# A change to a kernel

A Trainium2 kernel in raw Bass. Each change is traced through the code before it is run; then its result is given, and at the end why.

## The inputs

From the reference program:

~~~python
D_MODEL = 1024
BATCH = 1
SEQ = 512
DEPTH = 2
CHUNK = 64
EPS = 1e-6
HEAD_DIM = 64
ATTN_WIDTH = D_MODEL // 2
ATTN_HEADS = ATTN_WIDTH // HEAD_DIM
ROPE_DIM = HEAD_DIM // 4
ROPE_THETA = 500000.0
IDX_HEADS = 4
IDX_DIM = 64
IDX_SCALE = (IDX_DIM ** -0.5) * (IDX_HEADS ** -0.5)
TOPK_MAX = 256
QBLOCK = 64
CONV_WIDTH = D_MODEL // 2
CONV_GROUPS = 8
CONV_K = 3
N_BRANCH = 2
MLP_HIDDEN = 4 * D_MODEL
PROJ_SIZES = (ATTN_WIDTH, ATTN_WIDTH, ATTN_WIDTH, IDX_HEADS * IDX_DIM, IDX_DIM, IDX_HEADS,
              CONV_WIDTH, CONV_WIDTH, CONV_WIDTH, N_BRANCH * D_MODEL)
IN_COLS = sum(PROJ_SIZES)
DEPTH_2 = 1
ATTN_WIDTH_2 = D_MODEL // 2
ATTN_HEAD_DIM = 64
N_ATTN_HEADS = ATTN_WIDTH_2 // ATTN_HEAD_DIM
MLSTM_WIDTH = D_MODEL - ATTN_WIDTH_2
N_MLSTM_HEADS = 4
MLSTM_HEAD_DIM = MLSTM_WIDTH // N_MLSTM_HEADS
MLSTM_CHUNK = 64
CONV_WIDTH_2 = 4
DILATED_PATTERNS = ((128, 1), (512, 4), (2048, 16))
ATTN_BLOCK = 128
ATTN_SCALE = ATTN_HEAD_DIM ** -0.5
N_MOD = 6
def setup_inputs(seed=0):
    out = dict(first_inputs(seed))
    for name, value in second_inputs(seed + 1).items():
        if name != "x":
            out[name + "_2"] = value
    return out
def setup_inputs(seed=0):
    import zlib
    import numpy as np
    out = dict(_drawn_inputs(seed))
    spreads = {}
    factors = {'g_mix_2': 5.21,
     'b_conv_2': 64.0,
     'b_igate_2': 64.0,
     'q_norm_g_2': 8.0,
     'k_norm_g_2': 8.0,
     'mlstm_norm_g_2': 22.047,
     'g_ffn_2': 11.193}
    for name, (base, spread) in spreads.items():
        noise = np.random.default_rng([zlib.crc32(name.encode()), seed]).standard_normal(out[name].shape)
        drawn = base * np.exp(spread * noise) if base else spread * noise
        out[name] = __import__('jax').numpy.asarray(drawn.astype(out[name].dtype))
    for name, factor in factors.items():
        out[name] = (out[name] * factor).astype(out[name].dtype)
    return out
~~~

## The kernel

This version passes the check below. Parts that the changes do not touch are left out, as marked.

~~~python
import numpy as np
from contextlib import ExitStack
import concourse.bass as bass
from concourse import mybir
F32 = mybir.dt.float32
F32R = mybir.dt.float32r
ALU = mybir.AluOpType
ACT = mybir.ActivationFunctionType
AX_X = mybir.AxisListType.X
P = 128
S = 512
D = 1024
KT = D // P
LAYERS = 2
HEADS, HD = 8, 64
# ... lines 16 to 20 left out
MH = 4
CHUNKS = 4
D_FF = 2816
FF_TILES = [8, 8, 6]
EPS = 1e-6
NEG = -1.0e30
# ... lines 27 to 38 stand in the diff
SECOND_BANKS = [t % 4 for t in range(T_OUT)] + [n % 2 for n in range(KT)] + [n % 4 for n in range(KT)]
SECOND_BANKS += [(t - T_FF) % 4 for t in range(T_FF, T_FF + 2 * (SECOND_BLOCKS - C_FF))]
BLOCKS = LAYERS * LAYER_BLOCKS + SECOND_BLOCKS
def feed_forward():
    plan, j, hid = [], C_FF, 0
    for nt in FF_TILES:
        for b in range(nt + 4):
            kind = "down" if b >= nt else "up" if b % 2 else "gate"
# ... lines 47 to 58 stand in the diff
    for t, b in enumerate(SECOND_BANKS):
        j = C_FF + (t - T_FF) // 2
        if t >= T_FF and j in FAST:
            tiles.append(None)
# ... lines 63 to 69 left out
BANK_USES, FAST_USES = bank_uses()
def first_tile(j):
    return 2 * j + 2 * min(max(j - B_YCONV, 0), 2) + 2 * min(max(j - B_YATT, 0), 2)
LAYER_TILES = first_tile(LAYER_BLOCKS)
LAYER_BANKS = LAYER_TILES // 4 + 2 * (CHUNKS - 1)
TRI = [0, 128, 384, 768, 1280]
TRT = [0, 512, 896, 1152, 1280]
ROPE_SLOT = [0, 1, 2, 4, 5, 6, 7, 8, 9, 10, 11]
ROPE_GROUPS = ((0, 3), (3, 7), (7, 11))
ROTARY = HD // 4
# ... lines 80 to 98 left out
def nth(layer, per_layer, k, step=1):
    return layer * (per_layer * step) + k * step + step
# ... lines 101 to 103 left out
    before = first_tile(B_MLP) // 4
# ... lines 105 to 108 left out
def two_blocks(nc, weights, ada, c_rows, consts, rope, tri_bias, mult_bias, tri_mask, layer_params, params, x_in, selectors, out):
    with ExitStack() as ctx:
        def sb(name, shape, dt=F32, scope=ctx):
            return scope.enter_context(nc.sbuf_tensor(name, shape, dt))
        sb("front", [P, (ROW - FIRST_FREE % ROW) // 4])
        x = sb("x", [P, KT, S])
        a_hi = sb("a_hi", [P, KT, S], F32R)
        a_lo = sb("a_lo", [P, KT, S], F32R)
        w_raw = sb("w_raw", [P, 2, BLK])
        w_hi = sb("w_hi", [P, 2, BLK], F32R)
# ... lines 119 to 126 left out
        xs = [sb(f"xs{i}", [P, 2, HK, HS], F32R, x_parts_4) for i in range(4)]
# ... lines 128 to 132 left out
        xs_raw = sb("xs_raw", [P, 4, 2, HK * HS])
# ... lines 134 to 139 left out
        seven.close()
        sb("region_4", [P, 2, S])
        nine = ExitStack()
        ws2_m = sb("ws2_m", [P, 2, HK * P], F32R, nine)
# ... lines 144 to 149 stand in the diff
        q = sb("q", [P, AT, S], F32, one)
        k = sb("k", [P, AT, S], F32, one)
        iqk = sb("iqk", [P, 3, S], F32, one)
        pr = sb("pr", [P, TRI[TT]], F32, one)
        pt = sb("pt", [P, TRT[TT]], F32, one)
        one.close()
        two = ExitStack()
        b_hi = sb("b_hi", [P, KT, S], F32R, two)
        b_lo = sb("b_lo", [P, KT, S], F32R, two)
# ... lines 159 to 164 stand in the diff
        five = ExitStack()
        ws = sb("ws", [P, 2, 2, HK * P], F32R, five)
        sums_ff = sb("sums", [P, 7, HS], F32, five)
        p1_ff = sb("p1_copy", [P, HS], F32, five)
# ... lines 169 to 171 left out
        xs2_m = sb("xs2_m", [P, 2, HK, HS], F32R, ten)
# ... lines 173 to 178 left out
        sp = sb("sp", [P, SP_N])
        mod = sb("mod", [P, 48])
# ... lines 181 to 188 left out
        qcol = sb("qcol", [P, 3, 32])
# ... lines 190 to 194 left out
        ps = [ctx.enter_context(nc.psum_tensor(f"ps{b}", [P, S], F32)) for b in range(8)]
        def sem(name):
            return ctx.enter_context(nc.semaphore(name))
# ... lines 198 to 206 left out
        w_hi_ready = sem("w_hi_ready")
        v_halves = sem("v_halves")
        w_lo_ready = sem("w_lo_ready")
        tile_done = sem("tile_done")
        bank_free = [sem(f"bank_free{b}") for b in range(4)]
# ... lines 212 to 254 left out
        h_hi = sem("h_hi")
        h_split = sem("h_split")
# ... lines 257 to 318 left out
        t_used = sem("t_used")
        t_raw = sem("t_raw")
# ... lines 321 to 326 stand in the diff
        s_split = sem("s_split")
        s1_split = sem("s1_split")
# ... lines 329 to 334 left out
        def wcols(t, slot, deep, kt, c0, n):
            return t[:, slot, :].rearrange("p (k c) -> p k c", k=deep)[:, kt, c0:c0 + n]
# ... lines 337 to 364 left out
        def rotary(r, e):
            group = [r < end for _, end in ROPE_GROUPS].index(True)
            at = ROTARY * (2 * (r - ROPE_GROUPS[group][0]) + e)
# ... lines 368 to 370 left out
        def other_half(r, e, half_):
            group = rope_of(r)
            at = ROTARY * (2 * (r - ROPE_GROUPS[group][0]) + e) + half_ * ROTARY // 2
# ... lines 374 to 377 left out
        def in_bank(b):
            return ps[b][:, :].rearrange("p (k c) -> p k c", k=HK)
        def by_depth(t):
            return t.rearrange("p (k c) -> p k c", k=HK)
# ... lines 382 to 392 stand in the diff
        p1_copy = [g_flat[:, 7 * HS:8 * HS], p1_ff[:, :]]
        result = [[t[:, 2 * u:2 * u + 2, :].rearrange("p a b -> p (a b)") for u in range(2)] for t in sums]
        first_sq = [ps[b][:, :] for b in (3, 4, 5, 7)] * 2
        def f32(ap):
            return ap.bitcast(F32)
        @block.sync
        def _(sync):
# ... lines 400 to 409 left out
            sync.dma_start(w_raw[:, 1, :], weights[1]).then_inc(w_loaded[1], 16)
            for dst, src in ((kc[:, :], consts), (cs_rope[:, :, :], rope), (bias[:, 0:P], tri_bias)):
                sync.dma_start(dst, src).then_inc(setup_loaded, 16)
# ... lines 413 to 424 left out
            for n in range(2, BLOCKS):
                sync.wait_ge(w_lo_ready, 4 * (n - 1))
                if n - 2 in FAST_BLOCKS:
                    sync.wait_ge(s_sum, 4 * FAST_BLOCKS.index(n - 2) + 8)
                sync.dma_start(w_raw[:, n % 2, :], weights[n]).then_inc(w_loaded[n % 2], 16)
# ... lines 430 to 438 left out
        def _(pool):
            def low_piece(s, e):
                piece = slice(e * BLK // 4, (e + 1) * BLK // 4)
                nc.gpsimd.tensor_tensor(w_lo[:, s, piece], w_raw[:, s, piece], f32(w_hi[:, s, piece]), ALU.subtract
                                        ).then_inc(w_lo_ready, 1)
# ... lines 444 to 446 left out
                    low_piece(s, e)
            def split(n, s):
# ... lines 449 to 454 stand in the diff
            def split_fast(n, k_):
                s = n % 2
                pool.wait_ge(w_hi_ready, n - 1)
# ... lines 458 to 460 left out
                site = FF if n >= LAYERS * LAYER_BLOCKS else MLP
                hi, lo = sum_parts[site][0]
                nc.gpsimd.tensor_tensor(lo, s1_raw[site], f32(hi), ALU.subtract).then_inc(s1_split, 1)
# ... lines 464 to 466 left out
            def x_sum_low(l, i):
                hi, lo = x_sums[MLP][i]
                pool.wait_ge(t_hi, nth(l, 4, T_ORDER.index(i)))
                nc.gpsimd.tensor_tensor(lo, x_sums_f32[MLP][i], f32(hi), ALU.subtract).then_inc(t_split, 1)
# ... lines 471 to 475 left out
            for n in range(2, BLOCKS):
# ... lines 477 to 483 left out
                if l < LAYERS and j in (B_MLP + 6, B_MLP + 7):
                    for i in T_ORDER[0:2] if j == B_MLP + 6 else T_ORDER[2:4]:
# ... lines 486 to 491 stand in the diff
        def _(pe):
            def low_parts(L, first):
                waited = set()
                def low(kt, deep=KT):
                    part = kt * 4 // deep
                    if part not in waited:
# ... lines 498 to 527 stand in the diff
                    low(kt)
                    pe.wait_ge(hi_ready, count(kt))
                    parts = [[wcols(w, s, KT, kt, u * P, P) for w in (w_hi, w_lo)] for u in range(2)]
# ... lines 531 to 538 left out
            def token_tiles(L, t, s, tokens, half, low, uses):
                for tt in tokens:
                    b = (t + tt) % 4
                    if half == 0:
                        pe.wait_ge(bank_free[b], nth(L, LAYER_BANKS, uses(t + tt)))
                    for kt in range(AT):
# ... lines 545 to 547 left out
                        wh, wl = (wcols(w, s, AT, kt, 0, 4 * P) for w in (w_hi, w_lo))
# ... lines 549 to 569 left out
            def scores(L, pair, part):
# ... lines 571 to 574 left out
                for i, e in SCORE_ORDER[part]:
                    rows = slice(HD * e, HD * e + HD)
# ... lines 577 to 598 left out
            def beside(L, s):
# ... lines 600 to 606 left out
                if LOGIT_SLOT <= s < LOGIT_SLOT + IDX_HEADS:
# ... lines 608 to 612 left out
                    for i, e in LOGIT_ORDER[part]:
                        rows = slice(HD * e, HD * e + HD)
# ... lines 615 to 622 left out
                if 0 <= pair < AT:
                    if part == 0 and pair == 0:
                        pe.wait_ge(roped[1], nth(L, 1, 0, 32 * AT))
                        pe.wait_ge(roped[2], nth(L, 1, 0, 32 * AT))
                        pe.wait_ge(logits_used, nth(L, IDX_HEADS, IDX_HEADS - 1))
                    if part < 2:
# ... lines 629 to 656 stand in the diff
                free(1)
                low_ready(1)
                part(ps[1][:, left], raw(0, 1), b21).then_inc(part_done, 1)
                pe.wait_ge(s_split, fast_nth(L, k_, 2, 1))
                moving_ready(1)
                part(ps[1][:, right], forms[1], moving[1]).then_inc(part_done, 1)
                free(2)
                pe.wait_ge(s1_split, fast_nth(L, k_, 1, 2))
                moving_ready(0)
                part(ps[2][:, left], forms[0], moving[0]).then_inc(part_done, 1)
                low_ready(2)
                moving_ready(2)
                part(ps[2][:, right], raw(1, 0), moving[2]).then_inc(part_done, 1)
                free(3)
                pe.wait_ge(s_split, fast_nth(L, k_, 2, 2))
                part(ps[3][:, left], forms[2], b22).then_inc(part_done, 1)
                low_ready(3)
                moving_ready(3)
                part(ps[3][:, right], raw(1, 1), moving[3]).then_inc(tile_done, 2)
# ... lines 676 to 678 left out
            with pe.Fori(0, LAYERS) as L:
                for j in range(B_MLP):
                    s, t = j % 2, first_tile(j)
                    low = low_parts(L, 4 * j)
                    if j == B_IK:
                        tile(L, t, s, KT, 0, a_hi, a_lo, low, m=HD + IDX_HEADS, tiles=2,
                             between=lambda: sum_squares(L, 0), at=7)
# ... lines 686 to 704 left out
                    else:
                        src = (b_hi, b_lo) if j >= B_MIX else (a_hi, a_lo)
# ... lines 707 to 782 left out
            def normed_ready(e):
                def ready(kt):
                    if kt == 5 - e:
                        shift_turn(e)
                    pe.wait_ge(xm_split, e * KT + kt + 1)
                return ready
            def plain_pair(s, low):
                for u in range(2):
                    pe.wait_ge(bank_free[u], nth(L, LAYER_BANKS, BANK_USES[u]))
                for kt in range(KT):
# ... lines 793 to 800 left out
                    parts = [[wcols(w, s, KT, kt, u * P, P) for w in (w_hi, w_lo)] for u in range(2)]
# ... lines 802 to 812 left out
            def plain_gates(s, low):
                for u in range(2):
                    pe.wait_ge(bank_free[u], nth(L, LAYER_BANKS, BANK_USES[T_FF + u]))
                for kt in range(KT):
# ... lines 817 to 822 left out
                    parts = [[wcols(w, s, KT, kt, u * P, P) for w in (w_hi, w_lo)] for u in range(2)]
# ... lines 824 to 858 left out
            def m_maxima(h):
                if h == 0:
                    pe.wait_ge(row_split, 1)
                if h < 2:
                    b = (3, 2)[h]
                    pe.wait_ge(bank_free[b], nth(L, LAYER_BANKS, SECOND_BANKS[:T_OUT].count(b)))
                else:
# ... lines 866 to 871 stand in the diff
                if j == 0:
                    plain_pair(s, low)
                    continue
                if j == 1:
                    for u in range(2):
                        pe.wait_ge(bank_free[t + u], nth(L, LAYER_BANKS, BANK_USES[t + u]))
                    tile_pair([ps[t + u][:, :] for u in range(2)], s, (a_hi, a_lo), normed_ready(0), low)
                for u in range(2):
                    if C_VA <= j < C_IF or C_VM <= j < C_OG:
                        first = C_VA if j < C_IF else C_VM
# ... lines 882 to 888 stand in the diff
                        qk_sums(r)
                    for first in (AT + 1, 2 * AT + 1):
# ... lines 891 to 957 left out
            for n in range(4):
                pe.wait_ge(bank_free[n], nth(L, LAYER_BANKS, BANK_USES[T_OUT + KT + n]))
            tile_pair([ps[n][:, :] for n in range(4)], (C_OUT + 2) % 2, (a_hi, a_lo),
                      lambda kt: pe.wait_ge(m_split, kt + 1), lows[2], depth=AT)
            for n in range(4):
                t = T_OUT + KT + 4 + n
                pe.wait_ge(bank_free[n], nth(L, LAYER_BANKS, BANK_USES[t]))
# ... lines 965 to 971 stand in the diff
                    if j in FAST:
                        fast_block(L, FF, FAST.index(j), j, FAST_USES[j])
                        j += 1
                        continue
# ... lines 976 to 979 left out
                    if j == C_FF + 1:
                        for u in range(2):
                            pe.wait_ge(bank_free[2 + u], nth(L, LAYER_BANKS, BANK_USES[t + u]))
# ... lines 983 to 988 left out
                for b in range(4):
                    t = T_FF + 2 * (j - C_FF)
                    low = low_parts(L, 4 * j)
                    if b == 0:
# ... lines 993 to 1003 stand in the diff
        def _(act):
            def w_split(L, n, at=0):
                act.wait_ge(w_loaded[n % 2], nth(L, LAYER_BLOCKS // 2, at * 4 + n // 2, 16))
                nc.scalar.activation(w_hi[:, n % 2, :], w_raw[:, n % 2, :], ACT.Copy).then_inc(w_hi_ready, 1)
            def x_parts(n, gain, square_first=False):
                if square_first:
                    nc.scalar.activation(g[:, n % 2, :], x[:, n, :], ACT.Square).then_inc(x_sq, 1)
                nc.scalar.activation(a_hi[:, n, :], x[:, n, :], ACT.Copy, scale=gain).then_inc(x_hi, 1)
# ... lines 1012 to 1017 left out
            def exps(L, pair, part):
                for n, (i, e) in enumerate(MASK_ORDER[part]):
                    act.wait_ge(masked, nth(L, TT * HEADS, 2 * TT * pair + FIRST_MASKS * part + n))
                    row = probs[e][:, TRI[i]:TRI[i + 1]]
# ... lines 1022 to 1408 left out
            for h in range(MH + 2):
# ... lines 1410 to 1414 left out
                if h == MH:
                    m_sqrt(0, slice(0, 2))
                    act.wait_ge(tile_done, nth(L, LAYER_TILES, T_OUT + 3))
# ... lines 1418 to 1421 left out
            for h in range(2, MH):
                m_high(h)
                if h == 2:
                    act.wait_ge(tile_done, nth(L, LAYER_TILES, T_OUT + KT - 1))
                    w_split(L, C_OUT + 3)
            nc.scalar.activation(shift_parts[:, :, 0], mod[:, 3 * KT:4 * KT], ACT.Copy).then_inc(shift_hi, 1)
            for n in range(KT):
                act.wait_ge(tile_done, nth(L, LAYER_TILES, T_OUT + KT + n))
# ... lines 1430 to 1433 left out
                nc.scalar.activation(b_hi[:, n, :], x[:, n, :], ACT.Copy, scale=gs[:, KT + n:KT + n + 1]).then_inc(gate_hi, 1)
# ... lines 1435 to 1437 left out
            act.wait_ge(tile_done, nth(L, LAYER_TILES, T_FF + 1))
            w_split(L, C_FF + 2)
            def next_weights(j):
                f = j + 1
                if f not in FAST:
                    w_split(L, f)
                    if j in FAST:
# ... lines 1445 to 1450 stand in the diff
                    first_fast(f)
                    return
                late_parts(L, FF, FAST.index(f), f)
            def first_fast(f):
                act.wait_ge(h_ready, nth(L, 8 * CHUNKS, 1))
# ... lines 1456 to 1460 left out
                sum_high(L, FF, 0, 0)
                act.wait_ge(s_sum, fast_nth(L, 0, 4, 6))
                column_high(f, 1).then_inc(late_hi, 1)
# ... lines 1464 to 1469 stand in the diff
                act.wait_ge(tile_done, nth(L, LAYER_TILES, t + u))
                if j + 2 in FAST and u == (j not in FAST):
                    raw_copies(L, FAST.index(j + 2), j + 2)
                if j == C_FF:
                    act.wait_ge(gate_scaled, u + 1)
                    nc.scalar.activation(g[:, u, :], g[:, u, :], ACT.Silu, bias=shift_sum[:, u:u + 1]).then_inc(silu_done, 1)
                elif kind == "gate":
                    n = hid + b + u
                    if n >= 2:
                        act.wait_ge(h_ready, nth(L, 8 * CHUNKS, n - 2))
                    if j in FAST:
                        act.wait_ge(results_made, FAST.index(j) + 1)
                        nc.scalar.activation(g[:, 4 + u, :], result[FF][u], ACT.Silu, scale=(1.0, -1.0)[u]).then_inc(silu_done, 1)
                    else:
                        nc.scalar.activation(g[:, 4 + u, :], ps[SECOND_BANKS[t + u]][:, :], ACT.Silu).then_inc(silu_done, 1)
                        act.drain().then_inc(bank_free[SECOND_BANKS[t + u]], 1)
# ... lines 1486 to 1492 stand in the diff
                elif j in FAST:
                    p1_copy_out(L, FF, FAST.index(j))
                if j != FAST[0] - 1:
# ... lines 1496 to 1498 left out
        def _(dve):
            def tt(out_, a, b_, op):
                return nc.vector.tensor_tensor(out_, a, b_, op)
            def take(L, t, out_, scale):
                dve.wait_ge(tile_done, nth(L, LAYER_TILES, t))
# ... lines 1504 to 1985 left out
            for j in range(C_OUT):
                for u in range(2):
# ... lines 1988 to 1994 left out
                                qk_norm(first - AT - 1 + 2 * (t - first) + e)
                            dve.drain()
# ... lines 1997 to 2004 stand in the diff
                        tt(row_parts[F_ROW:F_ROW + MH, :], row_g, f32(row_parts[0:MH, :]), ALU.subtract
                           ).then_inc(row_split, 1)
# ... lines 2007 to 2132 left out
            def gate_low(n):
                dve.wait_ge(gate_hi, n + 1)
                nc.vector.scalar_tensor_tensor(b_lo[:, n, :], x[:, n, :], gs[:, KT + n:KT + n + 1], f32(b_hi[:, n, :]),
                                               ALU.mult, ALU.subtract).then_inc(gate_split, 1)
            shift_low(1)
            for n in range(KT):
                t = T_OUT + KT + n
                dve.wait_ge(tile_done, nth(L, LAYER_TILES, t))
# ... lines 2141 to 2149 left out
            modulated(KT, 1, 3 * KT)
            shift_taken(1)
            for u in range(2):
# ... lines 2153 to 2158 stand in the diff
                tt(apart, mod[:, shift + HK:shift + KT], mod[:, shift:shift + HK], ALU.subtract)
                for n in range(HK):
                    t1, t2, t3, t4 = (m[:, n, :] for m in x_sums_f32[FF])
                    near, far = cs_rope[:, 0, :], cs_rope[:, 1, :]
# ... lines 2163 to 2173 left out
                    if n == HK - 1:
                        for done in last:
                            done.then_inc(t_raw, 1)
                    dve.drain()
# ... lines 2178 to 2186 stand in the diff
                if j + 1 in FAST:
                    weight_sums(L, FF, FAST.index(j + 1), j + 1)
                if j == FAST[0] - 1:
                    x_sums_low(L, FF, 1)
                if j in FAST:
                    if kind == "up":
                        dve.wait_ge(silu_done, hid + b + 1)
# ... lines 2194 to 2205 stand in the diff
                    last_sums(L, FF, t)
                    dve.drain().then_inc(results_made, 1)
                if kind == "up":
                    for u in range(2):
# ... lines 2210 to 2214 left out
                        else:
                            dve.wait_ge(tile_done, nth(L, LAYER_TILES, t + u))
                            b_ = SECOND_BANKS[t + u]
                            tt(g[:, 6 + u, :], ps[b_][:, :], silu, ALU.mult).then_inc(bank_free[b_], 1)
# ... lines 2219 to 2235 stand in the diff
    ang = np.arange(S, dtype=np.float32)[:, None] * inv[None, :]
    c = np.zeros((P, 2, S), np.float32)
# ... lines 2238 to 2257 left out
def kernel(**inputs):
# ... lines 2259 to 2261 left out
    def blocks(w):
        depth, cols = w.shape
        wide = BLK * P // depth if depth in (512, 1024) else 256
        n = -(-cols // wide)
        full = np.zeros((max(depth, 512) if depth == 512 else 1024, n * wide), w.dtype)
        full[:depth, :cols] = w
        return full.reshape(-1, P, n, wide).transpose(2, 1, 0, 3).reshape(n, P, BLK)
    parts = []
    for l in range(LAYERS):
        w = a["w_in"][l]
        cut = np.split(w, np.cumsum([512, 512, 512, 256, 64, 4, 512, 512, 512, 1024]), axis=1)
        wq, wk, wv, wiq, wik, wiw, wb, wc, wh, wg0, wg1 = cut
# ... lines 2274 to 2277 left out
        parts += [blocks(wg1), blocks(a["w_conv_out"][l]), blocks(wg0), blocks(a["w_attn_out"][l]),
                  blocks(a["w_mix_out"][l])]
        for c in range(CHUNKS):
# ... lines 2281 to 2288 stand in the diff
    parts += [blocks(a["w_out_2"][0][:512]), blocks(a["w_out_2"][0][512:])]
    at = 0
# ... lines 2291 to 2297 stand in the diff
    def cols(vec):
        return vec.reshape(-1, P).T
    layer_params = np.stack([np.concatenate(
# ... lines 2301 to 2304 left out
    def rows4(vec, at=0):
# ... lines 2306 to 2308 left out
    params = np.concatenate(
        [cols(a["g_mix_2"][0]), cols(a["g_ffn_2"][0]), cols(a["norm_final"]), cols(a["b_conv_2"][0])]
        + [cols(a["w_conv_2"][0][t]) for t in range(4)]
        + [np.tile(a["q_norm_g_2"][0], 2)[:, None], np.tile(a["k_norm_g_2"][0], 2)[:, None],
# ... lines 2313 to 2319 left out
    arrays = {
# ... lines 2321 to 2329 left out
        "params": params,
        "x_in": a["x"][0].T,
# ... lines 2332 to 2338 stand in the diff
    r = run_bass_kernel_spmd(nc, [arrays], core_ids=[0])
    return np.ascontiguousarray(r.results[0]["out"].T)[None]
~~~

## The check

Each version is built for the chip and then run in the instruction-level simulator with its race detector on. The run must end, and the outputs must be finite and agree with the reference within bounds. A version can fail by a data race, a semaphore race, a deadlock, NaN or inf, wrong values, a read of memory that it has not written, or a refusal by the build. The simulator fills memory that was never written with NaN and refuses most reads of bytes that still belong to an earlier tile. The race detector takes semaphore waits and drains, with what follows from them, as order. Queue order serves between TensorE's matmuls and transposes, except in the row-tile case below; on another engine it does not order a compute instruction's write after an earlier compute instruction's read, whatever the distance. It also counts as data races, when nothing orders them, two engines on one PSUM bank and 32-partition quadrant, reads included; two matmuls from different row tiles of one tiling mode into one bank and quadrant; and two Pool instructions in which different Q7 cores both read or both write the same 16 partitions, the cores being counted from each operand's start partition. A wait on an engine's compute instruction covers its earlier compute instructions. Most reads of SBUF or PSUM bytes last written under another tensor's name are refused, padding included.

## Change 1, to the kernel above

~~~diff
--- before.py
+++ after.py
@@ -27,12 +27,14 @@
 OUTSIDE = -2.0e38
 TAKEN = -3.0e38
 BLK = 2048
-ROW, FIRST_FREE = 4 * S, 16512
+DMA_SCRATCH = 1024
+ROW, FIRST_FREE = 4 * S, DMA_SCRATCH + 128
 B_IQ, B_IK, B_Q, B_K, B_V, B_CONV, B_G1, B_YCONV, B_G0, B_YATT, B_MIX, B_MLP = 0, 1, 2, 4, 6, 8, 14, 18, 20, 24, 26, 30
 LAYER_BLOCKS = B_MLP + 8 * CHUNKS
 C_QA, C_KA, C_VA, C_IF, C_QM, C_KM, C_VM, C_OG, C_OUT, C_FF = 0, 2, 4, 6, 7, 9, 11, 13, 15, 19
 HEAD2_SLOTS = [t for t in range(2 * C_IF, 2 * C_OUT) if t != 2 * C_IF + 1]
-F_ROW = 32
+F_ROW, LOW_ROW = 32, 64
+IF_ROWS = LOW_ROW + F_ROW + MH
 SECOND_BLOCKS = C_FF + sum(n + 4 for n in FF_TILES)
 T_OUT = 2 * C_OUT
 T_FF = T_OUT + 2 * KT
@@ -47,12 +49,19 @@
             plan.append((j + b, kind, hid, b, nt))
         j, hid = j + nt + 4, hid + nt
     return plan
-FAST = [j for j, kind, *_ in feed_forward() if kind != "down" and j >= C_FF + 5]
+def fast_kind(j, kind, hid, b, nt):
+    if kind == "down":
+        return 0 < b - nt < (3 if nt == FF_TILES[-1] else 4)
+    return j >= C_FF + 5
+FIRST_DOWNS = [j for j, kind, hid, b, nt in feed_forward() if b == nt]
+FAST = [plan[0] for plan in feed_forward() if fast_kind(*plan)]
 UP = 4
 LAYER_FAST = UP * (CHUNKS - 1)
 FAST_BLOCKS = [l * LAYER_BLOCKS + B_MLP + 8 * c + b for l in range(LAYERS) for c in range(1, CHUNKS) for b in range(UP)]
 FAST_BLOCKS += [LAYERS * LAYER_BLOCKS + j for j in FAST]
 HK, HS = KT // 2, S // 2
+def h_slot(n, nt):
+    return n if n < nt // 2 else HK + n - nt // 2
 T_ORDER = (1, 0, 2, 3)
 def bank_uses():
     count, tiles, fast = [0] * 4, [], {}
@@ -144,6 +153,9 @@
         nine.close()
         mrows = sb("mrows", [F_ROW + MH, 2, S])
         kc = sb("kc", [P, K_N])
+        twelve = ExitStack()
+        late_raw = sb("late_raw", [P, HK * HS], F32, twelve)
+        twelve.close()
         rms = sb("rms", [P, S])
         mt = sb("mt", [P, S])
         one = ExitStack()
@@ -159,6 +171,10 @@
         two.close()
         one.enter_context(nc.sbuf_tensor("region_1", [P, 2 * KT * S], F32))
         ctx.enter_context(one)
+        thirteen = ExitStack()
+        hs = [sb(f"hs{i}", [P, 2, HK, HS], F32R, thirteen) for i in range(2)]
+        thirteen.close()
+        hs_raw = sb("hs_raw", [P, 2, 2, HK * HS])
         four = ExitStack()
         yc_all = sb("yc", [P, KT * S + 2 * TT * MH], F32, four)
         four.close()
@@ -321,6 +337,9 @@
         t_hi = sem("t_hi")
         t_split = sem("t_split")
         raw_copied = sem("raw_copied")
+        ht_raw = sem("ht_raw")
+        ht_hi = sem("ht_hi")
+        ht_split = sem("ht_split")
         s_sum = sem("s_sum")
         p1_used = sem("p1_used")
         s_hi = sem("s_hi")
@@ -382,11 +401,14 @@
         MLP, FF = 0, 1
         sum_parts = [[[by_depth(t[:, e, :]) for e in range(2)] for t in place]
                      for place in ((ws1_m, ws2_m, ws4_m), (ws[:, 0, :, :], ws[:, 1, :, :], ws4))]
-        x_sums = [[[t[:, e, :, :] for e in range(2)] for t in place] for place in ((xs[1], xs[2], xs2_m), xs)]
-        x_sums[MLP].append([m[:, 0:HK, HS:S] for m in (a_hi, a_lo)])
+        x_sums = [[[t[:, e, :, :] for e in range(2)] for t in place] for place in ((xs[1], xs[2], xs2_m), xs[0:3])]
+        for place in x_sums:
+            place.append([m[:, 0:HK, HS:S] for m in (a_hi, a_lo)])
+        h_sums = [[t[:, e, :, :] for e in range(2)] for t in (xs[3], *hs)] + [[m[:, 0:HK, HS:S] for m in (b_hi, b_lo)]]
+        h_sums_f32 = [t.rearrange("p (n t) -> p n t", n=HK) for t in (xs_raw[:, 3, 1, :], hs_raw[:, 0, 1, :], hs_raw[:, 1, 1, :], late_raw[:, :])]
         x_sums_f32 = [[t.rearrange("p (n t) -> p n t", n=HK) for t in place] for place in (
             (xs_raw[:, 1, 1, :], xs_raw[:, 2, 1, :], yc_all[:, 4 * S:6 * S], g[:, 2:4, :].rearrange("p a b -> p (a b)")),
-            [xs_raw[:, i, 1, :] for i in range(4)])]
+            [*(xs_raw[:, i, 1, :] for i in range(3)), late_raw[:, :]])]
         s1_raw = [by_depth(bias[:, P:P + HK * P]), by_depth(bias[:, 0:HK * P])]
         g_flat = g[:, 0:4, :].rearrange("p a b -> p (a b)")
         sums = [g_flat[:, 0:7 * HS].rearrange("p (a b) -> p a b", a=7), sums_ff[:, :, :]]
@@ -449,6 +471,10 @@
                 pool.wait_ge(w_hi_ready, n - 1)
                 for e in range(4):
                     low_piece(s, e)
+            def split_gates(n, s):
+                pool.wait_ge(w_hi_ready, n - 1)
+                raw, hi = (m[:, s, :].rearrange("p (k c) -> p k c", k=KT)[:, :, LOW_ROW:IF_ROWS] for m in (w_raw, w_hi))
+                nc.gpsimd.tensor_tensor(hi, raw, f32(hi), ALU.subtract).then_inc(w_lo_ready, 4)
             def low_quad(s, u, kh):
                 nc.gpsimd.tensor_tensor(quad(w_lo, s, u, kh), quad(w_raw, s, u, kh), f32(quad(w_hi, s, u, kh)), ALU.subtract
                                         ).then_inc(w_lo_ready, 1)
@@ -486,6 +512,8 @@
                         x_sum_low(l, i)
                 if n in FAST_BLOCKS:
                     split_fast(n, FAST_BLOCKS.index(n))
+                elif n == LAYERS * LAYER_BLOCKS + C_IF:
+                    split_gates(n, n % 2)
                 else:
                     split(n, n % 2)
         @block.tensor
@@ -498,30 +526,32 @@
                         waited.add(part)
                         pe.wait_ge(w_lo_ready, nth(L, 4 * LAYER_BLOCKS, first + part))
                 return low
-            def product(o, s, deep, depth, c0, m, hi, lo, low, tiles=1, between=None, at=5):
-                for kt in range(depth):
+            def product(o, s, deep, depth, c0, m, hi, lo, low, tiles=1, between=None, at=5, slots=None):
+                slots = slots or range(depth)
+                for kt in slots:
                     low(kt, deep)
                     if between is not None and kt == at:
                         between()
                     wh, wl = wcols(w_hi, s, deep, kt, c0, m), wcols(w_lo, s, deep, kt, c0, m)
-                    nc.tensor.matmul(o, wh, hi(kt), start=kt == 0, stop=False)
+                    nc.tensor.matmul(o, wh, hi(kt), start=kt == slots[0], stop=False)
                     nc.tensor.matmul(o, wh, lo(kt), start=False, stop=False)
-                    last = nc.tensor.matmul(o, wl, hi(kt), start=False, stop=kt == depth - 1)
+                    last = nc.tensor.matmul(o, wl, hi(kt), start=False, stop=kt == slots[-1])
                 last.then_inc(tile_done, tiles)
-            def tile(L, t, s, deep, c0, hi, lo, low, m=P, depth=None, uses=None, tiles=1, between=None, at=5):
+            def tile(L, t, s, deep, c0, hi, lo, low, m=P, depth=None, uses=None, tiles=1, between=None, at=5, slots=None):
                 pe.wait_ge(bank_free[t % 4], nth(L, LAYER_BANKS, t // 4 if uses is None else uses))
                 product(ps[t % 4][0:m, :], s, deep, depth or deep, c0, m,
-                        lambda kt: hi[:, kt, :], lambda kt: lo[:, kt, :], low, tiles, between, at)
-            def tile_pair(o, s, src, ready, low, depth=KT, deep=None):
-                for kt in range(depth):
-                    ready(kt)
+                        lambda kt: hi[:, kt, :], lambda kt: lo[:, kt, :], low, tiles, between, at, slots)
+            def tile_pair(o, s, src, ready, low, depth=KT, deep=None, slots=None):
+                slots = slots or range(depth)
+                for n, kt in enumerate(slots):
+                    ready(n)
                     low(kt, deep or depth)
                     for u in range(len(o)):
                         wh, wl = (wcols(w, s, deep or depth, kt, u * P, P) for w in (w_hi, w_lo))
-                        nc.tensor.matmul(o[u], wh, src[0][:, kt, :], start=kt == 0, stop=False)
+                        nc.tensor.matmul(o[u], wh, src[0][:, kt, :], start=n == 0, stop=False)
                         nc.tensor.matmul(o[u], wh, src[1][:, kt, :], start=False, stop=False)
-                        last = nc.tensor.matmul(o[u], wl, src[0][:, kt, :], start=False, stop=kt == depth - 1)
-                        if kt == depth - 1:
+                        last = nc.tensor.matmul(o[u], wl, src[0][:, kt, :], start=False, stop=n == depth - 1)
+                        if n == depth - 1:
                             last.then_inc(tile_done, 1)
             def high_first(o, s, hi_ready, lo_ready, count, low):
                 for kt in range(KT):
@@ -629,28 +659,28 @@
                         scores(L, pair, part)
                     else:
                         transposes(L, 2 * pair + part - 2)
-            def fast_block(L, site, k_, j, uses):
+            def fast_block(L, site, k_, j, uses, src=(a_hi, a_lo), moving=None, depth=HK, moving_ready=None):
                 s = j % 2
-                b11, b21, b22 = ([m[:, HK * kh:HK * (kh + 1), HS * th:HS * (th + 1)] for m in (a_hi, a_lo)]
+                b11, b21, b22 = ([m[:, HK * kh:HK * (kh + 1), HS * th:HS * (th + 1)] for m in src]
                                  for kh, th in ((0, 0), (1, 0), (1, 1)))
                 def raw(u, kh):
                     return [quad(w, s, u, kh) for w in (w_hi, w_lo)]
                 def part(o, form, moving):
                     (fh, fl), (mh, ml) = form, moving
-                    for kt in range(HK):
+                    for kt in range(depth):
                         nc.tensor.matmul(o, fh[:, kt, :], mh[:, kt, :], start=kt == 0, stop=False)
                         nc.tensor.matmul(o, fh[:, kt, :], ml[:, kt, :], start=False, stop=False)
-                        last = nc.tensor.matmul(o, fl[:, kt, :], mh[:, kt, :], start=False, stop=kt == HK - 1)
+                        last = nc.tensor.matmul(o, fl[:, kt, :], mh[:, kt, :], start=False, stop=kt == depth - 1)
                     return last
                 def low_ready(i):
                     pe.wait_ge(w_lo_ready, nth(L, 4 * LAYER_BLOCKS, 4 * j + i))
                 def free(b):
                     pe.wait_ge(bank_free[b], nth(L, LAYER_BANKS, uses[b]))
-                def moving_ready(i):
+                def x_sum_ready(i):
                     if k_ == 0:
                         pe.wait_ge(t_split, nth(L, 4, T_ORDER.index(i)))
                 left, right = slice(0, HS), slice(HS, S)
-                forms, moving = sum_parts[site], x_sums[site]
+                forms, moving, moving_ready = sum_parts[site], moving or x_sums[site], moving_ready or x_sum_ready
                 free(0)
                 low_ready(0)
                 part(ps[0][:, left], raw(0, 0), b11).then_inc(part_done, 1)
@@ -866,6 +896,14 @@
                     pe.wait_ge(m_gap, h)
                 nc.tensor.matmul(m_bank[h], sel_parts[:, h * P:(h + 1) * P], row_parts,
                                  start=True, stop=True).then_inc(m_bc, 1)
+            def gate_rows(t, s):
+                pe.wait_ge(bank_free[t % 4], nth(L, LAYER_BANKS, BANK_USES[t]))
+                pe.wait_ge(w_lo_ready, nth(L, 4 * LAYER_BLOCKS, 4 * C_IF + 3))
+                for kt in range(KT):
+                    for part in (a_hi, a_lo):
+                        last = nc.tensor.matmul(ps[t % 4][0:IF_ROWS, :], wcols(w_hi, s, KT, kt, 0, IF_ROWS), part[:, kt, :],
+                                                start=kt == 0 and part is a_hi, stop=kt == KT - 1 and part is a_lo)
+                last.then_inc(tile_done, 2)
             for j in range(C_OUT):
                 s, t = j % 2, 2 * j
                 low = low_parts(L, 4 * j)
@@ -882,7 +920,7 @@
                         token_tiles(L, 2 * first, s, (2 * u, 2 * u + 1), j - first, low, lambda n: BANK_USES[n])
                     elif j == C_IF:
                         if u == 0:
-                            tile(L, t, s, KT, 0, a_hi, a_lo, low, m=F_ROW + MH, tiles=2)
+                            gate_rows(t, s)
                     elif j > 1:
                         tile(L, t + u, s, KT, u * P, a_hi, a_lo, low)
                     for r in {3: (0, 1), 4: (2, 3)}.get(t + u, (t + u - 1,) if 5 <= t + u <= 8 else ()):
@@ -965,7 +1003,8 @@
                 product(ps[n][:, :], (C_OUT + 3) % 2, AT, AT, n * P, P, lambda kt: a_hi[:, kt, :], lambda kt: a_lo[:, kt, :],
                         lows[3])
             j, hid = C_FF, 0
-            for nt in FF_TILES:
+            for part_, nt in enumerate(FF_TILES):
+                slots = [h_slot(n, nt) for n in range(nt)]
                 for b in range(nt):
                     t = T_FF + 2 * (j - C_FF)
                     low = low_parts(L, 4 * j)
@@ -993,11 +1032,18 @@
                         for u in range(2):
                             pe.wait_ge(bank_free[SECOND_BANKS[t + u]], nth(L, LAYER_BANKS, BANK_USES[t + u]))
                         tile_pair([ps[SECOND_BANKS[t + u]][:, :] for u in range(2)], j % 2, (b_hi, b_lo),
-                                  lambda kt: pe.wait_ge(h_split, nth(L, 8 * CHUNKS, hid + kt)), low, depth=nt, deep=KT)
+                                  lambda kt: pe.wait_ge(h_split, nth(L, 8 * CHUNKS, hid + kt)), low, depth=nt, deep=KT,
+                                  slots=slots)
+                        j += 1
+                        continue
+                    if j in FAST:
+                        fast_block(L, FF, FAST.index(j), j, FAST_USES[j], (b_hi, b_lo), h_sums, nt // 2,
+                                   lambda i: pe.wait_ge(ht_split, 4 * part_ + T_ORDER.index(i) + 1))
                         j += 1
                         continue
                     for u in range(2):
-                        tile(L, SECOND_BANKS[t + u], j % 2, KT, u * P, b_hi, b_lo, low, depth=nt, uses=BANK_USES[t + u])
+                        tile(L, SECOND_BANKS[t + u], j % 2, KT, u * P, b_hi, b_lo, low, depth=nt, uses=BANK_USES[t + u],
+                             slots=slots)
                     j += 1
                 hid += nt
         @block.scalar
@@ -1445,6 +1491,9 @@
                         p1_copy_out(L, FF, FAST.index(j))
                     return
                 column_high(f, 0).then_inc(w_hi_ready, 1)
+                if j in FIRST_DOWNS:
+                    for i in T_ORDER[0:3]:
+                        h_sum_high(FIRST_DOWNS.index(j), i)
                 if j in FAST:
                     p1_copy_out(L, FF, FAST.index(j))
                 if f == FAST[0]:
@@ -1464,6 +1513,9 @@
                 x_sum_high(L, FF, 2)
                 sum_high(L, FF, 0, 2)
                 x_sum_high(L, FF, 3)
+            def h_sum_high(part_, i):
+                act.wait_ge(ht_raw, 4 * part_ + T_ORDER.index(i) + 1)
+                nc.scalar.activation(h_sums[i][0], h_sums_f32[i], ACT.Copy).then_inc(ht_hi, 1)
             def evict(j, u):
                 _, kind, hid, b, nt = feed_forward()[j - C_FF]
                 t = T_FF + 2 * (j - C_FF)
@@ -1486,7 +1538,9 @@
                 elif kind == "up":
                     n = hid + b - 1 + u
                     act.wait_ge(h_ready, nth(L, 8 * CHUNKS, n))
-                    nc.scalar.activation(b_hi[:, n - hid, :], g[:, 6 + u, :], ACT.Copy).then_inc(h_hi, 1)
+                    nc.scalar.activation(b_hi[:, h_slot(n - hid, nt), :], g[:, 6 + u, :], ACT.Copy).then_inc(h_hi, 1)
+                if j in FIRST_DOWNS and u == 1:
+                    h_sum_high(FIRST_DOWNS.index(j), T_ORDER[3])
             for j in range(C_FF, SECOND_BLOCKS):
                 if C_FF + 2 <= j < SECOND_BLOCKS - 1:
                     next_weights(j)
@@ -1997,8 +2051,11 @@
                     if j == C_IF:
                         dve.wait_ge(tile_done, nth(L, LAYER_TILES, t))
                         row, col, at = (row_b, SP_BF, F_ROW) if u else (row_a, SP_BI, 0)
-                        nc.vector.tensor_scalar(row, ps[(t - u) % 4][at:at + MH, :], sp[at:at + MH, col:col + 1], None,
-                                                ALU.add).then_inc(bank_free[(t - u + 1 - u) % 4], 1)
+                        gates = ps[(t - u) % 4]
+                        nc.vector.tensor_scalar(row, gates[at:at + MH, :], sp[at:at + MH, col:col + 1], None, ALU.add)
+                        dve.drain()
+                        tt(row, row, gates[LOW_ROW + at:LOW_ROW + at + MH, :], ALU.add
+                           ).then_inc(bank_free[(t - u + 1 - u) % 4], 1)
                         dve.drain().then_inc(f_ready, 1) if u else dve.drain()
                     if t == 2 * C_VM + 6:
                         dve.wait_ge(row_hi, 1)
@@ -2153,6 +2210,8 @@
                 dve.wait_ge(tile_done, nth(L, LAYER_TILES, T_FF + u))
                 tt(g[:, u, :], ps[u][:, :], rms[:, :], ALU.mult).then_inc(bank_free[u], 1)
                 dve.drain().then_inc(gate_scaled, 1)
+            minus_gate = qcol[:, 0, 0:KT]
+            nc.vector.tensor_scalar(minus_gate, mod[:, 5 * KT:6 * KT], -1.0, None, ALU.mult)
             def x_sums_raw():
                 shift = 3 * KT
                 apart = next_gain[:, 0:HK]
@@ -2178,9 +2237,25 @@
             for j, kind, hid, b, nt in feed_forward():
                 t = T_FF + 2 * (j - C_FF)
                 def h_low(n):
+                    at = h_slot(n - hid, nt)
                     dve.wait_ge(h_hi, nth(L, 8 * CHUNKS, n))
-                    tt(b_lo[:, n - hid, :], g[:, 6 + n % 2, :], f32(b_hi[:, n - hid, :]), ALU.subtract
-                       ).then_inc(h_split, 1)
+                    tt(b_lo[:, at, :], g[:, 6 + n % 2, :], f32(b_hi[:, at, :]), ALU.subtract).then_inc(h_split, 1)
+                def h_forms(n):
+                    far, i = divmod(n, nt // 2)
+                    t1, t2, t3, t4 = (m[:, i, :] for m in h_sums_f32)
+                    left, right = g[:, 6 + n % 2, 0:HS], g[:, 6 + n % 2, HS:S]
+                    if far == 0:
+                        tt(t1, left, right, ALU.subtract)
+                        nc.vector.tensor_copy(t3, right)
+                        return
+                    nc.vector.scalar_tensor_tensor(t2, right, -1.0, t1, ALU.mult, ALU.subtract)
+                    tt(t3, right, t3, ALU.subtract)
+                    dve.drain()
+                    nc.vector.scalar_tensor_tensor(t4, left, -1.0, t2, ALU.mult, ALU.subtract)
+                def h_sum_low(i):
+                    hi, lo = h_sums[i]
+                    dve.wait_ge(ht_hi, 4 * FIRST_DOWNS.index(j) + T_ORDER.index(i) + 1)
+                    tt(lo, h_sums_f32[i], f32(hi), ALU.subtract).then_inc(ht_split, 1)
                 if j == FAST[0] - 3:
                     x_sums_raw()
                 k_ = FAST.index(j) if j in FAST else -1
@@ -2194,12 +2269,17 @@
                     first_sums(L, FF, k_)
                 if j + 1 in FAST:
                     sum_low(L, FF, FAST.index(j + 1), 1)
+                if j in FIRST_DOWNS:
+                    h_sum_low(1)
+                    h_sum_low(0)
                 if j == FAST[0] - 1:
                     x_sums_low(L, FF, 0, 2)
                 if j in FAST:
                     middle_sums(L, FF, k_)
                 if j + 1 in FAST:
                     sum_low(L, FF, FAST.index(j + 1), 2)
+                if j in FIRST_DOWNS:
+                    h_sum_low(2)
                 if j == FAST[0] - 1:
                     x_sums_low(L, FF, 3)
                 if j in FAST:
@@ -2219,17 +2299,27 @@
                         dve.drain().then_inc(h_ready, 1)
                     for u in range(2):
                         h_low(hid + b - 1 + u)
-                    dve.drain()
+                    for u in range(2):
+                        h_forms(b - 1 + u)
+                    if j + 1 in FIRST_DOWNS:
+                        dve.drain().then_inc(ht_raw, 4)
+                    else:
+                        dve.drain()
                 if kind == "down":
                     for u in range(2):
                         n = 2 * (b - nt) + u
-                        dve.wait_ge(tile_done, nth(L, LAYER_TILES, t + u))
-                        last = nc.vector.scalar_tensor_tensor(x[:, n, :], ps[SECOND_BANKS[t + u]][:, :],
-                                                              mod[:, 5 * KT + n:5 * KT + n + 1], x[:, n, :],
-                                                              ALU.mult, ALU.add)
-                        last.then_inc(bank_free[SECOND_BANKS[t + u]], 1)
+                        gate = mod[:, 5 * KT + n:5 * KT + n + 1]
+                        if j in FAST:
+                            nc.vector.scalar_tensor_tensor(x[:, n, :], result[FF][u], (gate, minus_gate[:, n:n + 1])[u],
+                                                           x[:, n, :], ALU.mult, ALU.add)
+                        else:
+                            dve.wait_ge(tile_done, nth(L, LAYER_TILES, t + u))
+                            nc.vector.scalar_tensor_tensor(x[:, n, :], ps[SECOND_BANKS[t + u]][:, :], gate, x[:, n, :],
+                                                           ALU.mult, ALU.add).then_inc(bank_free[SECOND_BANKS[t + u]], 1)
                         if nt == FF_TILES[-1]:
                             dve.drain().then_inc(x_final, 1)
+                if j in FIRST_DOWNS:
+                    h_sum_low(3)
 def rope_constants():
     half = HD // 8
     inv = (1.0 / (np.float32(500000.0) ** (np.arange(0, 2 * half, 2, dtype=np.float32) / np.float32(2 * half)))).astype(np.float32)
@@ -2281,8 +2371,9 @@
             parts += [blocks(a["w_mlp_up"][l][:, 1024 * c:1024 * c + 1024]),
                       blocks(a["w_mlp_down"][l][1024 * c:1024 * c + 1024])]
     w = a["w_in_2"][0]
-    wif = np.zeros((D, F_ROW + MH), w.dtype)
-    wif[:, 0:MH], wif[:, F_ROW:] = w[:, 3584:3588], w[:, 3588:3592]
+    wif = np.zeros((D, IF_ROWS), w.dtype)
+    for at in (0, LOW_ROW):
+        wif[:, at:at + MH], wif[:, at + F_ROW:at + F_ROW + MH] = w[:, 3584:3588], w[:, 3588:3592]
     parts += [blocks(m) for m in (w[:, 0:512], w[:, 512:1024], w[:512, 1024:1536], w[512:, 1024:1536], wif,
                                   w[:, 1536:2048], w[:, 2048:2560], w[:512, 2560:3072], w[512:, 2560:3072],
                                   w[:, 3072:3584])]
@@ -2291,7 +2382,10 @@
     for nt in FF_TILES:
         for i in range(0, nt, 2):
             parts += [blocks(a[m][0][:, at + P * i:at + P * i + 256]) for m in ("w_gate_2", "w_up_2")]
-        parts += [blocks(a["w_down_2"][0][at:at + P * nt])]
+        rows = np.zeros((D, D), w.dtype)
+        for n in range(nt):
+            rows[P * h_slot(n, nt):P * h_slot(n, nt) + P] = a["w_down_2"][0][at + P * n:at + P * n + P]
+        parts += [blocks(rows)]
         at += P * nt
     weights = np.concatenate(parts)
     assert weights.shape[0] == BLOCKS
@@ -2332,7 +2426,7 @@
         "selectors": selectors,
     }
     arrays = {f"in_{n}": np.ascontiguousarray(v) for n, v in arrays.items()}
-    nc = bacc.Bacc("TRN2", target_bir_lowering=False, num_devices=1)
+    nc = bacc.Bacc("TRN2", target_bir_lowering=False, num_devices=1, dynamic_dma_scratch_size=DMA_SCRATCH)
     args = [nc.dram_tensor(n, v.shape, mybir.dt.from_np(v.dtype), kind="ExternalInput").ap() for n, v in arrays.items()]
     args.append(nc.dram_tensor("out", (D, S), F32, kind="ExternalOutput").ap())
     two_blocks(nc, *args)
~~~

### Trace

1. Hunks in diff order.
 - `DMA_SCRATCH`, `FIRST_FREE`, `LOW_ROW`, `IF_ROWS`: SBUF start and gate row layout.
 - `fast_kind`, `FIRST_DOWNS`, `FAST`: which feed-forward blocks take the fast (seven-product) form.
 - `h_slot`: depth slot of a hidden tile in `b_hi`/`b_lo`.
 - `late_raw` placed over `rms`/`mt`; `hs`/`hs_raw` added.
 - Semaphores `ht_raw`, `ht_hi`, `ht_split`.
 - `x_sums[FF][3]` moves to `a_hi`/`a_lo`; `h_sums` and `h_sums_f32` are new, the fourth in `b_hi`/`b_lo`.
 - Pool `split_gates`; PE `gate_rows`.
 - `product`, `tile`, `tile_pair` gain `slots`; `fast_block` gains `src`, `moving`, `depth`, `moving_ready`.
 - ACT `h_sum_high`; DVE `h_forms`, `h_sum_low`, `minus_gate`, fast down accumulation.
 - Host: doubled gate columns, down rows reordered, Bacc scratch size.

2. Space. `hs_raw` is 2*2*1024*4 = 16384 bytes per partition and stays allocated. Before, `FIRST_FREE % ROW` = 16512 % 2048 = 128, the front pad was 1920 and `x` began at 18432. Now 1152 % 2048 = 1152, the pad is 896 and `x` begins at 2048. The saving is 16384 bytes, equal to the growth. That closes with no net change.

3. Gate rows. `split_gates` writes raw minus high over columns 64..99 of `w_hi`, whose weights equal columns 0..35. One increment of 4 replaces four of 1, and `gate_rows` waits for `4 * C_IF + 3` plus one. Output is 100 partitions of one bank. DVE adds rows 64.. and 96.. to the rows at 0 and 32: one PSUM and one SBUF input, with a drain between write and reread. `bank_free` is incremented once per u as before. Closed.

4. FAST. With `C_FF` = 19, part 0 has j = 19..26 for gates and ups, 27..30 for downs. Fast: 24, 25, 26, 28, 29, 30. Part 1: gates and ups 31..38 fast, 39 plain, 40..42 fast. Part 2: 43..48 fast; 49 is the first down; `0 < b - nt < 3` makes 50 and 51 fast and leaves 52 (b - nt = 3) plain. `FIRST_DOWNS` = [27, 39, 49].

5. Slots. For nt = 8, n maps to itself. For nt = 6, n = 0, 1, 2 go to 0, 1, 2 and n = 3, 4, 5 go to 4, 5, 6. The host writes the down rows by the same function. `tile_pair` calls `ready(n)` with the position and uses `slots` for depth; start and stop follow n. `product` starts at `slots[0]` and stops at `slots[-1]`. Slots 3 and 7 are never read when nt = 6, since `depth` = 3. Closed.

6. `h_forms`. For nt = 6 the up blocks give n pairs (0,1), (2,3), (4,5). n = 3 reads t1[0] and t3[0], made in the first pair, with a drain in between. n = 5 reads index 2, made by n = 2 in the previous pair, also drained. Within a far form, t2 is drained before t4 reads it. With near halves b11, b12 and far halves b21, b22: t1 = b11 - b12, t2 = -b22 - t1, t3 = b22 - b12, t4 = -b21 - t2 = b11 - b12 - b21 + b22. `ht_raw` rises by 4 on the drain of the last up, so part 2 reaches 12 as `h_sum_high` needs.

7. Reuse of raw buffers. `xs_raw[:, 3, 1, :]` and `hs_raw[:, i, 1, :]` share bytes with the low halves of their sums. Does part 1's `h_forms` overwrite a low half that PE still reads? DVE has by then made the results of down 30 from its products, which come after the PE reads. Closed. ACT reads are covered by the `ht_hi` waits in `h_sum_low`, and DVE drains follow before the next forms.

8. `late_raw` is also `x_sums_f32[FF][3]`, written in `x_sums_raw` at j = 21. Its indices 0 and 1 share bytes with `rms`. The visible read of `rms` for the first gate pair precedes it. Whether the form loop itself reads `rms` stands in the left-out lines 2163 to 2173, so this stays open.

9. `x_sums[FF][3]` writes `a_hi[:, 0:HK, HS:S]`. Does any later block read this quadrant? From j = 24 on, every gate and up is fast and takes only b11, b21 and b22 from `a_hi`, and the sums. The evictions of block 23, which order it after the plain reads, appear to sit in left-out lines of `first_fast`; nothing printed contradicts that. No fault follows here.

10. `h_sums[3]` is `[m[:, 0:HK, HS:S] for m in (b_hi, b_lo)]`, quadrant b12 of the hidden activations. Its writers are `h_sum_high(FIRST_DOWNS.index(j), T_ORDER[3])`, in `evict(j, 1)` after that tile's `tile_done`, and `h_sum_low(3)` on DVE. The first down reads the full operand before that. Part 0: block 27 finishes, t4 is stored, then 28, 29 and 30 read only b11, b21, b22 and the sums. Part 1 has the same shape with 39 and 40..42. The next part rewrites b12 with fresh hidden tiles, so those two parts close.

11. Part 2: block 49 reads complete `b_hi`. ACT and DVE then store t4 into slots 0..2, columns 256..511. Blocks 50 and 51 are fast. Block 52 is not in `FAST`, so PE reaches `tile(L, SECOND_BANKS[t + u], j % 2, KT, u * P, b_hi, b_lo, low, depth=nt, ...)`, whose moving operands are `hi[:, kt, :]` and `lo[:, kt, :]` over all 512 columns. Are kt = 0, 1, 2 still the hidden tiles on the right half? No printed line restores them.

12. Could block 52 be issued before the overwrite? Fast block 50 waits through `moving_ready(3)` for `ht_split >= 4 * 2 + 3 + 1 = 12`, which is met only by `h_sum_low(3)`, after the ACT write. Block 52 follows on the PE queue. It therefore always multiplies t4 = b11 - b12 - b21 + b22 where b12 belongs. This is synchronised: no race and no unwritten bytes. The names written and read are both `b_hi` and `b_lo`, so no refusal arises either.

13. Effect. Block 52 makes output tiles n = 6 and 7, added into `x[:, 6:8, :]` with the gate `mod[...]`. Tokens 256..511 of those 256 features get a wrong contribution from three of the six hidden tiles, of the size of the activations.

14. Remaining places. `minus_gate` is written well before its first fast down, with drains between. Scale (gate, -gate) matches the signed second result, as `(1.0, -1.0)[u]` does for Silu. Fast downs read `result[FF]` after the `results_made` drain. `bank_free` counts come from `bank_uses`, which is keyed on `FAST`.

15. Ranking. The overwritten b12 read by block 52 is certain on every schedule and yields finite wrong numbers. The open point in step 8 could stop the run earlier, but no printed line shows it. The forecast is a completed run whose output disagrees with the reference.

Verdict before the run: it gives wrong values (chance of passing: 6 in 100).

### Result

The version read memory that it had not written, or went out of bounds.

~~~text
RuntimeError: Attempt to read data for sbuf tensor hs_raw (id: 44) accessed memory that's potentially conflicting with
  - hs0 (line 121, 
~~~

## Trying a fix

The message, cut after "line 121,", refuses a read through `hs_raw` of bytes held by `hs0`, which covers `hs_raw[:, 0]`. `h_forms` writes index `i` below `nt // 2`: four indices for `nt` = 8, three for 6. `h_sum_low(1)` of part 1 wrote all four low blocks as `hs0`. Part 2 rewrites 0..2; its first `h_sum_high`, i = 1, reads all four, hence old index 3. The unsliced activation set this off; `h_sum_low` repeats it. Both need `nt // 2` blocks, matching what PE consumes. Step 11's fault also stands: block 52 reads the overwritten quadrant. After block 48, `xs[0]` has no printed reader, so part 2's fourth form can go there, keeping block 52 plain; making it fast would alter bank counts partly left out.

~~~diff
--- before.py
+++ after.py
@@ -407,4 +407,7 @@
         h_sums = [[t[:, e, :, :] for e in range(2)] for t in (xs[3], *hs)] + [[m[:, 0:HK, HS:S] for m in (b_hi, b_lo)]]
         h_sums_f32 = [t.rearrange("p (n t) -> p n t", n=HK) for t in (xs_raw[:, 3, 1, :], hs_raw[:, 0, 1, :], hs_raw[:, 1, 1, :], late_raw[:, :])]
+        h_places = [h_sums, h_sums, h_sums[0:3] + [x_sums[FF][0]]]
+        def h_sum(part_, i):
+            return [m[:, 0:FF_TILES[part_] // 2, :] for m in (*h_places[part_][i], h_sums_f32[i])]
         x_sums_f32 = [[t.rearrange("p (n t) -> p n t", n=HK) for t in place] for place in (
             (xs_raw[:, 1, 1, :], xs_raw[:, 2, 1, :], yc_all[:, 4 * S:6 * S], g[:, 2:4, :].rearrange("p a b -> p (a b)")),
@@ -1038,5 +1041,5 @@
                         continue
                     if j in FAST:
-                        fast_block(L, FF, FAST.index(j), j, FAST_USES[j], (b_hi, b_lo), h_sums, nt // 2,
+                        fast_block(L, FF, FAST.index(j), j, FAST_USES[j], (b_hi, b_lo), h_places[part_], nt // 2,
                                    lambda i: pe.wait_ge(ht_split, 4 * part_ + T_ORDER.index(i) + 1))
                         j += 1
@@ -1516,5 +1519,6 @@
             def h_sum_high(part_, i):
                 act.wait_ge(ht_raw, 4 * part_ + T_ORDER.index(i) + 1)
-                nc.scalar.activation(h_sums[i][0], h_sums_f32[i], ACT.Copy).then_inc(ht_hi, 1)
+                hi, _, raw = h_sum(part_, i)
+                nc.scalar.activation(hi, raw, ACT.Copy).then_inc(ht_hi, 1)
             def evict(j, u):
                 _, kind, hid, b, nt = feed_forward()[j - C_FF]
@@ -2254,7 +2258,7 @@
                     nc.vector.scalar_tensor_tensor(t4, left, -1.0, t2, ALU.mult, ALU.subtract)
                 def h_sum_low(i):
-                    hi, lo = h_sums[i]
+                    hi, lo, raw = h_sum(FIRST_DOWNS.index(j), i)
                     dve.wait_ge(ht_hi, 4 * FIRST_DOWNS.index(j) + T_ORDER.index(i) + 1)
-                    tt(lo, h_sums_f32[i], f32(hi), ALU.subtract).then_inc(ht_split, 1)
+                    tt(lo, raw, f32(hi), ALU.subtract).then_inc(ht_split, 1)
                 if j == FAST[0] - 3:
                     x_sums_raw()
~~~

Part 2 now reads only forms written in part 2, and block 52 keeps its right-hand quadrant. ACT writes `xs[0]` after block 49's `tile_done`, hence after block 48's reads; DVE follows through `ht_hi`. Semaphore counts and allocations stay as they were. The remaining risk lies in left-out lines that could use `xs` bytes, in races not reported before the refusal, and in further faults behind it. A pass is likelier than not. Chance of passing: 77 in 100.

The patched version passed the check.

The run confirms that the refusal is gone and that the outputs agree with the reference; the patched version was not run on a chip. Because the slices and `h_places` went in together, neither is proven alone, and block 52's wrong values were never seen. This cures the fault without a new wait: the stale read is no longer made, and block 52 stays plain. `xs[0]` is occupied until block 51; by the printed lines `xs[1]` would also serve.

## Why change 1 failed

The rule that decides is the check's: most reads of bytes last written under another tensor's name are refused, this activation's among them. Before the change `hs` and `hs_raw` did not exist and every feed-forward down block was plain, so no sum of hidden tiles was formed. In parts 0 and 1 the forms fill the whole depth before ACT reads it. By the code a chip would take no harm from this fault: index 3 would only produce a sum slot that `fast_block` with depth 3 never multiplies.

The trace in hindsight. Step 5 closed with "Slots 3 and 7 are never read when nt = 6", which checked only the PE loops. `h_sum_high` and `h_sum_low` took whole operands. Step 11 has the same slip: it says that t4 is stored into slots 0..2, but the unsliced copy and subtraction write slot 3 as well. Step 7 saw the shared bytes but asked only whether part 1 overwrites a low half still in use, not whose name index 3 carries in part 2. Comparing `divmod(n, nt // 2)` with the operand of the copy would have shown it. Step 12's "no unwritten bytes" and its claim of no refusal hold for block 52's reads of `b_hi` and `b_lo`, but say nothing of the raw buffers; step 15's forecast of a completed run is false.

The second fault, block 52 reading the overwritten quadrant, holds by the code but comes after block 49's sums, so the refusal hid it. The patched version does not have it, since part 2 stores its fourth form in `xs[0]`.

To carry over. When a scratch buffer aliased under two tensor names serves parts of different depth, compare the indices written in the shallow part with the full extent of every engine's read there, not only with the matmul depth.
